# A change to a kernel

A Trainium2 kernel in raw Bass. Each change is traced through the code before it is run; then its result is given, and at the end why.

## The inputs

From the reference program:

~~~python
D_MODEL = 1024
BATCH = 1
SEQ = 512
DEPTH = 1
DEC_BATCH = 1
DEC_SEQ = 32
PAST_LEN = 512
CHUNK = 64
GDN_HEADS = 8
GDN_DK = 128
GDN_DV = 128
GDN_DIM = GDN_HEADS * GDN_DK
GDN_VDIM = GDN_HEADS * GDN_DV
QKV_DIM = 2 * GDN_DIM + GDN_VDIM
CONV_W = 4
LRU_WIDTH = D_MODEL
LRU_BLOCKS = 8
LRU_BW = LRU_WIDTH // LRU_BLOCKS
LRU_C = 8.0
V_END = QKV_DIM
Z_END = V_END + GDN_VDIM
B_END = Z_END + GDN_HEADS
A_END = B_END + GDN_HEADS
LX_END = A_END + LRU_WIDTH
IN_DIM = LX_END + LRU_WIDTH
MIX_DIM = GDN_VDIM + LRU_WIDTH
N_EXPERTS = 64
TOP_K = 8
N_GROUPS = 8
TOPK_GROUPS = 4
EXPERT_FF = 256
SHARED_FF = 256
ROUTED_SCALE = 2.5
MOE_BLOCK = 128
DN_ALPHA = (2.0 * DEPTH) ** 0.25
DN_BETA = (8.0 * DEPTH) ** -0.25
LN_EPS = 1e-5
RMS_EPS = 1e-6
kernel_name = 'hybrid_gdn_rglru_moe_stream_step'
~~~

The reference program's inputs, by name, type and shape:

~~~text
x_prompt: float32 [1, 512, 1024]
x_sample: float32 [1, 32, 1024]
state_gdn_conv: float32 [1, 1, 3, 3072]
state_gdn: float32 [1, 1, 8, 128, 128]
state_lru_conv: float32 [1, 1, 3, 1024]
state_lru: float32 [1, 1, 1024]
w_in: float32 [1, 1024, 6160]
gdn_conv_w: float32 [1, 4, 3072]
gdn_a_log: float32 [1, 8]
gdn_dt_bias: float32 [1, 8]
gdn_norm_w: float32 [1, 128]
lru_conv_w: float32 [1, 4, 1024]
lru_conv_b: float32 [1, 1024]
lru_wa: float32 [1, 8, 128, 128]
lru_ba: float32 [1, 1024]
lru_wx: float32 [1, 8, 128, 128]
lru_bx: float32 [1, 1024]
lru_lambda: float32 [1, 1024]
w_out: float32 [1, 2048, 1024]
ln1_g: float32 [1, 1024]
ln1_b: float32 [1, 1024]
router_w: float32 [1, 1024, 64]
router_bias: float32 [1, 64]
exp_w_gate: float32 [1, 64, 1024, 256]
exp_w_up: float32 [1, 64, 1024, 256]
exp_w_down: float32 [1, 64, 256, 1024]
sh_w_gate: float32 [1, 1024, 256]
sh_w_up: float32 [1, 1024, 256]
sh_w_down: float32 [1, 256, 1024]
ln2_g: float32 [1, 1024]
ln2_b: float32 [1, 1024]
~~~

## The kernel

This version passes the check below. Parts that the changes do not touch are left out, as marked.

~~~python
import functools
from contextlib import ExitStack
import numpy as np
import concourse.bass as bass
from concourse import mybir
F32 = mybir.dt.float32
BF16 = mybir.dt.bfloat16
I32 = mybir.dt.int32
U32 = mybir.dt.uint32
F32R = mybir.dt.float32r
ALU = mybir.AluOpType
ACT = mybir.ActivationFunctionType
AX = mybir.AxisListType
P = 128
D = 1024
# ... lines 16 to 18 left out
DC = D // P
TILES = SEQ // P
# ... lines 21 to 27 left out
TW = S0 + DEC + 1
HALF = TW // 2
RW = TW + GAP
NE = 64
TOPK = 8
NG = 8
TOPG = 4
GE = NE // NG
FF = 256
# ... lines 37 to 42 stand in the diff
ALPHA = 2.0 ** 0.25
LN_EPS = 1e-5
RMS_EPS = 1e-6
# ... lines 46 to 50 left out
for _name, _n in (("ident", P), ("tri", P), ("before", P), ("ones", P), ("experts", NE), ("valid", TILES + 1), ("row", 1), ("ln_eps", 1), ("over", TILES + 1),
# ... lines 52 to 65 left out
    def __init__(self, engine, sem, base=0):
        self.engine, self.sem, self.n, self.base = engine, sem, 0, base
# ... lines 68 to 73 left out
    def link(self, instruction):
        self.done(instruction).wait()
# ... lines 76 to 79 left out
        at, n = self.table[name]
# ... lines 81 to 99 left out
class Memory:
    def __init__(self, nc, ctx):
# ... lines 102 to 107 left out
        self.ids = self.sbuf(ctx, "slot_ids", NE * 4, U32)
# ... lines 109 to 111 left out
        self.sums = [*(self.carve(self.kept_wide, D * i, D) for i in range(TILES)), self.carve(self.kept_rows, 0, D)]
        self.sums_begun = [ctx.enter_context(nc.semaphore(f"residual_{n}_loaded")) for n in range(TILES + 1)]
        self.norm_loaded = ctx.enter_context(nc.semaphore("last_norm_loaded"))
        self.w_out_begun = ctx.enter_context(nc.semaphore("w_out_first_loaded"))
        self.cleared = ctx.enter_context(nc.semaphore("table_cleared"))
        self.bank = [ctx.enter_context(nc.psum_tensor(f"bank{i}", [P, 512], F32)) for i in range(8)]
    def sbuf(self, ctx, name, words, dt=F32):
        return ctx.enter_context(self.nc.sbuf_tensor(name, [P, words], dt))
# ... lines 120 to 128 left out
    def shared_weights(self, ctx):
# ... lines 130 to 134 left out
        self.rows = [self.carve(self.zt, D * i, D) for i in range(ROWS)]
        self.rows_gathered = [ctx.enter_context(self.nc.semaphore(f"rows_gathered_{i}")) for i in range(ROWS)]
        self.gu_loaded, self.dn_loaded = ([ctx.enter_context(self.nc.semaphore(f"expert_{n}_loaded_{i}"))
                                           for i in range(RAW)] for n in ("gate_up", "down"))
# ... lines 139 to 145 left out
def projection_stage(nc, mem, dram):
    with ExitStack() as ctx:
        def sem(name):
            return ctx.enter_context(nc.semaphore(name))
        C, PR = mem.consts, mem.params
        carve = mem.carve
        def take(name, *dims, dt=F32):
            return carve(mem.sbuf(ctx, name, int(np.prod(dims)), dt), 0, *dims)
        w_raw = [carve(mem.w_out_first, DC * P * i, DC, P) for i in range(2)]
        w_hi = [take(f"w_hi{i}", DC, P, dt=F32R) for i in range(2)]
        w_lo = [take(f"w_lo{i}", DC, P, dt=F32R) for i in range(2)]
        x_hi, x_lo = take("x_hi", DC, TW, dt=F32R), take("x_lo", DC, TW, dt=F32R)
        t_r = carve(mem.kept_wide, 0, DC, TW)
        raw = [carve(mem.kept_rows, RW * i, RW) for i in range(4)]
        conv = [take(f"conv{i}", TW) for i in range(2)]
# ... lines 161 to 163 left out
        x_t, mult = zt, zt
# ... lines 165 to 182 left out
        s_xhi, s_xlo = sem("x_hi_ready"), sem("x_lo_ready")
# ... lines 184 to 200 left out
        empty = mem.ids[:, :].bitcast(F32).rearrange("p (e c) -> p e c", c=4)
        block = ctx.enter_context(nc.Block())
        @block.sync
        def _(sp):
# ... lines 205 to 212 left out
            for half in range(2):
                ks = slice(4 * half, 4 * half + 4)
# ... lines 215 to 224 left out
            for chunk in range(TILES + 1):
                sp.dma_start(table[chunk], mem.ids[:, :]).then_inc(mem.cleared, 16)
# ... lines 227 to 239 left out
        def project(pe, n, j, first=False):
# ... lines 241 to 244 left out
            for half in range(2):
                out = mem.bank[2 * (j % 2) + half][:, 0:HALF]
                at = slice(half * HALF, (half + 1) * HALF)
                for k in range(DC):
                    if isinstance(n, int) and n == 0 and half == 0:
                        pe.wait_ge(s_xlo, k + 1)
# ... lines 251 to 308 left out
        def _(act):
# ... lines 310 to 345 left out
            for k in range(DC):
                act.wait_ge(s_x[k // 4], 16)
                nc.scalar.activation(x_hi[:, k, :], x_t[:, k, :], ACT.Copy).then_inc(s_xhi, 1)
# ... lines 349 to 398 left out
        def _(dve):
            steps = Steps(dve, s_v)
            def split(m):
                if m < NCH:
                    dve.wait_ge(s_whi, m + 1)
                    nc.vector.tensor_tensor(w_lo[m % 2], w_raw[m % 2], w_hi[m % 2], ALU.subtract).then_inc(s_wlo, 1)
# ... lines 405 to 449 left out
            for k in range(DC):
                dve.wait_ge(s_xhi, k + 1)
                nc.vector.tensor_tensor(x_lo[:, k, :], x_t[:, k, :], x_hi[:, k, :], ALU.subtract).then_inc(s_xlo, 1)
# ... lines 453 to 513 left out
def delta_rule_stage(nc, mem, dram, spent):
    with ExitStack() as ctx:
        def sem(name):
            return ctx.enter_context(nc.semaphore(name))
        C, PR = mem.consts, mem.params
# ... lines 519 to 553 left out
        s_xt, s_xc = sem("inverse_turned"), sem("inverse_ready")
# ... lines 555 to 606 left out
        def _(pe):
            def sums(t):
# ... lines 609 to 645 left out
            def with_k(t, which, first_bank, read, done):
                w = tiles[t][2]
                k, other = columns(t)[1], columns(t)[which]
                for g, hs in groups:
                    pe.wait_ge(read, 2 * t + g + 1)
# ... lines 651 to 669 left out
                            last = nc.tensor.transpose(out, left, C("ident")[0:w, 0:w])
# ... lines 671 to 681 left out
                            last = nc.tensor.transpose(out, left, C("ident")[0:w, 0:w])
                    last.then_inc(s_px, 1)
            def turn_inverse(t, level):
                w = tiles[t][2]
                xt = x_inv_t[t % 2]
                for q, _ in pairs:
# ... lines 688 to 691 left out
                    last.then_inc(s_xt, 1)
# ... lines 693 to 743 left out
            def on_state(t, which, done, read=None):
# ... lines 745 to 750 left out
                for g, hs in groups:
                    if read:
                        pe.wait_ge(read, 2 * t + g + 1)
# ... lines 754 to 850 left out
        def _(act):
# ... lines 852 to 875 left out
            def decays(t):
                w = tiles[t][2]
                for g, hs in groups:
# ... lines 879 to 881 left out
                    for h in range(4):
                        rows = in_bank(row_banks(t) + g, w, w)[:, h, :] if t < TILES else few(6, 0)[:, 4 * g + h, :]
# ... lines 884 to 913 left out
            def copy_inverse(t, level):
                w = tiles[t][2]
                for q, hs in pairs:
                    act.wait_ge(s_xt, turned_steps(t, level, q))
# ... lines 918 to 945 left out
        def _(pool):
# ... lines 947 to 969 left out
            def log_decays(t):
# ... lines 971 to 973 left out
                pool.tensor_tensor(rg[0:w, :, 0:w], C("tri")[0:w, 0:w].unsqueeze(1).to_broadcast([w, H, w]),
                                   g_[0:w, t, :].unsqueeze(2).to_broadcast([w, H, w]), ALU.mult).then_inc(s_rg, 1)
# ... lines 976 to 1003 left out
        def _(dve):
# ... lines 1005 to 1051 left out
            def few_step(n):
# ... lines 1053 to 1058 left out
                if n % 2 == 0:
# ... lines 1060 to 1063 left out
                    if not level:
                        dve.wait_ge(s_p_few, 1)
                        nc.vector.tensor_tensor(x_inv_few[0:DEC], eye_few, joined_few[0:DEC], ALU.subtract)
                else:
                    dve.wait_ge(s_px_few, level + 1)
                    if 0 < level < levels_few - 1:
                        nc.vector.tensor_tensor(x_inv_few[0:DEC], x_inv_few[0:DEC], few(7, 0), ALU.subtract)
                    nc.vector.tensor_tensor(x_inv_t_few[0:DEC], x_inv_t_few[0:DEC] if level else eye_few, few(7, 1),
                                            ALU.subtract).then_inc(s_x_few, 1)
# ... lines 1073 to 1088 left out
            def join(t, level):
                w = tiles[t][2]
                xt = x_inv_t[t % 2]
                eye = C("ident")[0:w, 0:w].unsqueeze(1).to_broadcast([w, 2, w])
# ... lines 1093 to 1098 left out
                for q, hs in pairs:
                    if not level:
                        dve.wait_ge(s_p, inverse_steps(t, level, q))
                        nc.vector.tensor_tensor(x_inv[0:w, hs, 0:w], eye, joined[0:w, hs, 0:w], ALU.subtract)
                    dve.wait_ge(s_px, inverse_steps(t, level, q))
                    nc.vector.tensor_tensor(xt[0:w, hs, 0:w], xt[0:w, hs, 0:w] if level else eye,
                                            inverse_bank(t, q, w), ALU.subtract).then_inc(s_x, 1)
# ... lines 1106 to 1139 left out
            def scale_o(t):
                w, out = tiles[t][2], of_state(t)[3]
                nc.vector.tensor_tensor(out[0:w], out[0:w], o_rs[t // TILES][0:w].unsqueeze(2).to_broadcast([w, H, P]),
# ... lines 1143 to 1149 left out
            nc.vector.tensor_tensor(egd, gtot, gsum, ALU.subtract).then_inc(s_left, 1)
            nc.vector.tensor_copy(ident_b[:, :], C("ident"))
            nc.vector.tensor_copy(future_b[:, :].rearrange("p (h i) -> p h i", h=4),
                                  mem.delta_consts("future").unsqueeze(1).to_broadcast([P, 4, P])).then_inc(s_setup, 1)
# ... lines 1154 to 1187 left out
ROWS = 3
# ... lines 1189 to 1197 left out
def read_tokens(pool, dram, into, index):
    return pool.indirect_dma_start(out=into, out_offset=None, in_=dram["h1"],
                                   in_offset=bass.IndirectOffsetOnAxis(ap=index, axis=0),
                                   bounds_check=T - 1, oob_is_err=False)
class Routing:
    def __init__(self, mem):
        at = 0
        def take(*dims):
            nonlocal at
            view = mem.carve(mem.routing, at, *dims)
            at += int(np.prod(dims))
            return view
        self.chosen = mem.carve(mem.chosen, 0, TILES + 1, NE)
        self.ids = mem.carve(mem.ids, 0, NE, 4)
        self.extra_expert, self.extra_chunk = (take(P).bitcast(I32) for _ in range(2))
        self.n_extra = take(2).bitcast(I32)
        self.count, self.n, self.upto, self.first, self.begun = (take(NE) for _ in range(5))
        self.over = take(NE, TILES)
        self.extra_col = take(2)
def layer_norm(nc, steps, x, stats, gain, bias):
    for i in range(2):
        last = nc.vector.bn_stats(stats[:, 6 * i:6 * i + 6], x[:, 512 * i:512 * i + 512])
    steps.link(last)
    steps.link(nc.vector.bn_aggr(stats[:, 12:14], stats[:, 0:12]))
    steps.done(nc.vector.scalar_tensor_tensor(x, x, stats[:, 12:13], gain, ALU.subtract, ALU.mult))
# ... lines 1223 to 1228 left out
def mixing_stage(nc, mem, dram, route, spent, ctx, work):
    def sem(name):
        return ctx.enter_context(nc.semaphore(name))
    C, PR = mem.consts, mem.params
# ... lines 1233 to 1239 left out
    at = 0
    def take(*dims):
        nonlocal at
        view = carve(work, at, *dims)
        at += int(np.prod(dims))
        return view
    w_gu, h1_t, ln = take(DC, 2 * FF), take(DC, TW), take(2, D)
    w_dn, w_router = carve(mem.states, 0, FC, D), take(DC, NE)
    state = [carve(mem.states, H * P * i, H, P) for i in range(2)]
    mixed = h1_t
    act_g, hidden_t = [take(TW - 2 * P) for _ in range(2)], take(FC, TW)
    stats, biased, masked = take(32), take(NE), take(NE)
    scores = [take(NE) for _ in range(2)]
    best, group, group_best, group_f = take(NG, 8), take(NG), take(NG), take(NG)
    group_i, top_i = take(8).bitcast(U32), take(8).bitcast(U32)
    group_eq, group_on, penalty, top_v, total = take(NG, TOPG), take(NG), take(NG), take(8), take(2)
    expert, weight, rank = take(TOPK), take(TOPK), take(TOPK)
    hot, hot_s = take(TOPK, NE), take(TOPK, NE)
    entry_f = take(TILES + 1, TOPK, 4)
# ... lines 1259 to 1264 stand in the diff
    s_sh, s_ln, s_dnw = sem("shared_loaded"), sem("norm_loaded"), sem("shared_down_loaded")
    s_state, s_stored = sem("last_states_ready"), sem("states_stored")
    s_x = [sem(f"x_loaded_{t}") for t in range(TILES + 1)]
    s_copied, s_turned = sem("mix_copied"), sem("mix_turned")
    s_mix, s_x1, s_h1, s_ht, s_htr = sem("mixed"), sem("mix_read"), sem("h1_ready"), sem("h1_transposed"), sem("h1_t_ready")
    s_scored, s_sc, s_gu, s_g, s_hid = (sem("scores_ready"), sem("scores_read"), sem("shared_up"),
                                        sem("shared_gate_ready"), sem("shared_hidden"))
    s_dn, s_acc = sem("shared_down"), sem("residual_ready")
    s_h1out = [sem(f"h1_stored_{t}") for t in range(TILES + 1)]
# ... lines 1274 to 1279 stand in the diff
        return slice(tiles[t][1], tiles[t][1] + tiles[t][2])
    def group_columns(g):
        return slice(2 * P, TW - 1) if g == 0 else slice(0, 2 * P)
    def down_pair(i):
        return (4, 0, 4, 2, 4)[i]
    def sync(sp):
# ... lines 1286 to 1304 left out
        def store_h1(i):
            t, w = ORDER[i], tiles[ORDER[i]][2]
            sp.wait_ge(s_h1, i + 1)
            sp.dma_start(dram["h1"][P * t:P * t + w, :], h1[t][0:w]).then_inc(s_h1out[t], 16)
        for i in range(len(GROUPS[0])):
            store_h1(i)
        sp.wait_ge(s_mix, 2 * DC)
# ... lines 1312 to 1314 left out
            store_h1(i)
        for i, t in enumerate(ORDER):
# ... lines 1317 to 1323 stand in the diff
                if n >= 2:
                    pe.wait_ge(s_copied, n - 1)
# ... lines 1326 to 1332 left out
            if fs[-1] == 2 * DC - 1:
                last.then_inc(s_mix, 1)
        def turn_mixed(i):
# ... lines 1336 to 1339 left out
            for d in range(DC):
                last = nc.tensor.transpose(mem.bank[2 + d // 4][0:w, P * (d % 4):P * (d % 4) + P],
                                           mixed[:, d, columns(t)], C("ident"))
            last.then_inc(s_turned, 1)
        def turn_h1(i):
# ... lines 1345 to 1350 left out
            for k in range(DC):
                last = nc.tensor.transpose(mem.bank[4 + k // 4][:, P * (k % 4):P * (k % 4) + w],
                                           h1[t][0:w, P * k:P * k + P], C("ident")[0:w, 0:w])
# ... lines 1354 to 1365 left out
        def ranks(i):
# ... lines 1367 to 1369 left out
            for other in range(i + 1):
                last = nc.tensor.matmul(mem.bank[7][:, 0:NE], before_b[:, :] if other == i else ones_b[:, :],
                                        route.chosen[:, ORDER[other], :], start=(other == 0), stop=(other == i))
# ... lines 1373 to 1389 left out
        def shared_down(i):
# ... lines 1391 to 1395 left out
            elif i in (2, 4):
                pe.wait_ge(s_acc, i - 1)
# ... lines 1398 to 1401 left out
            last.then_inc(s_dn, 1)
        def count():
            pe.wait_ge(s_sc, TILES + 1)
            for t in range(TILES + 1):
# ... lines 1406 to 1413 stand in the diff
            last.then_inc(s_extra_row, 1)
        halves = (range(0, DC), range(DC, 2 * DC))
# ... lines 1416 to 1455 left out
        ranks(4)
        count()
# ... lines 1458 to 1465 stand in the diff
            cols = group_columns(g)
            act.wait_ge(s_mix, n + 1)
            nc.scalar.activation(mixed[:, d, cols], mem.bank[d % 2][:, 0:cols.stop - cols.start], ACT.Copy)\
# ... lines 1469 to 1510 left out
        gate(2)
        gate(3)
# ... lines 1513 to 1524 stand in the diff
            sc, bi, ma = scores[i % 2][0:w], biased[0:w], masked[0:w]
            experts = C("experts")[0:w]
# ... lines 1527 to 1535 left out
            steps.link(nc.vector.tensor_tensor(
                group_eq[0:w], experts[:, 0:NG].unsqueeze(2).to_broadcast([w, NG, TOPG]),
                group_f[0:w, 0:TOPG].unsqueeze(1).to_broadcast([w, NG, TOPG]), ALU.is_equal))
# ... lines 1539 to 1541 left out
            steps.link(nc.vector.tensor_tensor(by_group[1], by_group[0],
                                               group_on[0:w].unsqueeze(2).to_broadcast([w, NG, GE]), ALU.mult))
            steps.link(nc.vector.tensor_tensor(by_group[1], by_group[1],
                                               penalty[0:w].unsqueeze(2).to_broadcast([w, NG, GE]), ALU.add))
# ... lines 1546 to 1548 left out
            steps.link(nc.vector.tensor_tensor(
                hot[0:w], experts.unsqueeze(1).to_broadcast([w, TOPK, NE]),
                expert[0:w].unsqueeze(2).to_broadcast([w, TOPK, NE]), ALU.is_equal))
            steps.link(nc.vector.tensor_reduce(ma, hot[0:w].rearrange("p j e -> p e j"), AX.X, ALU.add))
            nc.vector.tensor_copy(route.chosen[0:w, t, :], ma).then_inc(s_sel, 1)
            steps.link(nc.vector.tensor_tensor(hot_s[0:w], hot[0:w], sc.unsqueeze(1).to_broadcast([w, TOPK, NE]),
# ... lines 1555 to 1557 left out
            steps.link(nc.vector.reciprocal(total[0:w, 1:2], total[0:w, 0:1]))
            steps.link(nc.vector.tensor_scalar(entry_f[0:w, t, :, 2], weight[0:w], total[0:w, 1:2],
                                               SCALE, ALU.mult, ALU.mult))
# ... lines 1561 to 1572 stand in the diff
            dve.wait_ge(s_turned, i + 1)
            for n in range(2):
                half = h1[t][0:w, 512 * n:512 * n + 512]
# ... lines 1576 to 1579 left out
        def shared_hidden(u):
            cols = group_columns(u // FC)
            dve.wait_ge(s_g, u + 1)
            dve.wait_ge(s_gu, 2 * u + 2)
            nc.vector.tensor_tensor(hidden_t[:, u % FC, cols], act_g[u % 2][:, 0:cols.stop - cols.start],
                                    mem.bank[2 * (u % 2) + 1][:, 0:cols.stop - cols.start], ALU.mult)\
                .then_inc(s_hid, 1)
        def add_shared(i):
            t, w = ORDER[i], tiles[ORDER[i]][2]
            dve.wait_ge(s_dn, i + 1)
            dve.wait_ge(s_h1out[t], 16)
# ... lines 1591 to 1594 left out
            last.then_inc(s_acc, 1)
        def list_extra():
            r = route
            dve.wait_ge(s_count, 1)
            steps.link(nc.vector.tensor_copy(r.count, mem.bank[6][:, NE:2 * NE]))
            steps.link(nc.vector.tensor_tensor(r.over, r.count.unsqueeze(2).to_broadcast([P, NE, TILES]),
                                               C("over")[:, 1:].unsqueeze(1).to_broadcast([P, NE, TILES]), ALU.is_gt))
            steps.link(nc.vector.tensor_reduce(r.n, r.over, AX.X, ALU.add))
# ... lines 1603 to 1605 left out
            steps.link(nc.vector.tensor_tensor(r.first, r.upto, r.n, ALU.subtract))
            steps.link(nc.vector.tensor_scalar(r.n, r.upto, C("row"), None, ALU.is_le))
            steps.link(nc.vector.tensor_reduce(r.extra_col[:, 0:1], r.n, AX.X, ALU.add))
            steps.link(nc.vector.tensor_scalar(r.extra_col[:, 0:1], r.extra_col[:, 0:1], NE - 1.0, None, ALU.min))
            steps.link(nc.vector.tensor_scalar(r.begun, r.first, C("row"), None, ALU.is_le))
            steps.link(nc.vector.tensor_tensor(r.begun, r.begun, r.first, ALU.mult))
            steps.link(nc.vector.tensor_reduce(r.extra_col[:, 1:2], r.begun, AX.X, ALU.max))
            steps.link(nc.vector.scalar_tensor_tensor(r.extra_col[:, 1:2], C("row"), 1.0, r.extra_col[:, 1:2],
                                                      ALU.add, ALU.subtract))
            nc.vector.tensor_scalar(r.extra_col[:, 1:2], r.extra_col[:, 1:2], float(TILES), None, ALU.min)\
                .then_inc(s_extra, 1)
        for i, bank in enumerate((6, 4)):
# ... lines 1618 to 1635 left out
        shared_hidden(0)
        choose(3)
        place(3)
        shared_hidden(1)
# ... lines 1640 to 1651 stand in the diff
    def gpsimd(pool):
        pool.sem_clear(spent)
# ... lines 1654 to 1659 stand in the diff
                                        out_offset=bass.IndirectOffsetOnAxis(ap=dest[0:w, t, j:j + 1], axis=0),
                                        in_=entry[0:w, t, j, :], in_offset=None, bounds_check=RANKS * NE - 1,
                                        oob_is_err=False).then_inc(s_listed, 16)
# ... lines 1663 to 1676 stand in the diff
    C = mem.consts
    carve = mem.carve
    def take(name, *dims, dt=F32):
        return carve(mem.sbuf(ctx, name, int(np.prod(dims)), dt), 0, *dims)
    w_gu, w_dn = mem.w_gu, mem.w_dn
    w_hi, w_lo, x_hi, x_lo = [], [], [], []
    for i in range(2):
        w_hi.append(take(f"gate_up_hi{i}", W_GU, dt=F32R))
        w_lo.append(take(f"gate_up_lo{i}", W_GU, dt=F32R))
        x_hi.append(take(f"rows_hi{i}", DC, P, dt=F32R))
        x_lo.append(take(f"rows_lo{i}", DC, P, dt=F32R))
    rows = mem.rows
    act_g, hidden = (carve(mem.zt, D * ROWS + FF * i, FF) for i in range(2))
    hidden_t = carve(mem.zt, D * ROWS + 2 * FF, FC, P)
    y = [carve(mem.lru, D * i, D) for i in range(Y_ROWS)]
    x_t = carve(rows[1], 0, DC, P)
    extra_ids = ctx.enter_context(nc.sbuf_tensor("extra_ids", [P, 4], U32))
    ids = route.ids
    weight = mem.ids[:, :].bitcast(F32).rearrange("p (e c) -> p e c", c=4)
    extra_weight = extra_ids[:, 2:3].bitcast(F32)
    s_gu_w, s_dn_w = mem.gu_loaded, mem.dn_loaded
    s_whi, s_wlo = sem("weights_hi_ready"), sem("weights_lo_ready")
    s_rows = mem.rows_gathered
    s_xt, s_xhi, s_xlo = sem("row_halves_transposed"), sem("row_halves_hi_ready"), sem("row_halves_lo_ready")
# ... lines 1701 to 1704 left out
    s_xfree, s_xload, s_xrows, s_xrt, s_xtr = (sem("extra_buffers_free"), sem("extra_loaded"), sem("extra_rows_gathered"),
                                               sem("extra_rows_transposed"), sem("extra_rows_t_ready"))
    s_xgu, s_xg, s_xhid, s_xhdt, s_xhdr = (sem("extra_up_ready"), sem("extra_gate_ready"), sem("extra_hidden_ready"),
# ... lines 1708 to 1714 stand in the diff
    def extra_blocks(engine, body, n=None):
        if n is None:
            n = extra_count(engine)
# ... lines 1718 to 1727 left out
    def in_fours(bank):
        return bank[:, :].rearrange("p (k i) -> p k i", k=4)
# ... lines 1730 to 1735 left out
    def split_first_lo(q):
        nc.vector.wait_ge(s_whi, q + 1)
        nc.vector.tensor_tensor(quarter(w_lo[0], q), quarter(w_gu[0], q), quarter(w_hi[0], q),
                                ALU.subtract).then_inc(s_wlo, 1)
    def sync(sp):
# ... lines 1741 to 1748 left out
        def load_residual(n):
            t, _, w, _, _ = combine_order()[n]
            sp.dma_start(mem.sums[n][0:w], dram["residual"][P * t:P * t + w, :]).then_inc(mem.sums_begun[n], 16)
        sp.wait_ge(s_mixed_stored, 16 * (TILES + 1))
# ... lines 1753 to 1759 left out
        def extra(i):
            e = sp.value_load(route.extra_expert[0:1, bass.ds(i, 1)], min_val=0, max_val=NE - 1)
            c = sp.value_load(route.extra_chunk[0:1, bass.ds(i, 1)], min_val=1, max_val=TILES)
# ... lines 1763 to 1770 left out
        extra_blocks(sp, extra)
    def gpsimd(pool):
# ... lines 1773 to 1776 left out
        def gather(b):
            if b >= NE:
                return
            pool.wait_ge(s_xt, 2 * (b - ROWS) + 2)
            read_tokens(pool, dram, rows[b % ROWS], ids[:, b, 0:1]).then_inc(s_rows[b % ROWS], 16)
        def scatter(b):
            pool.wait_ge(s_y0, b + 1)
            pool.wait_ge(s_y1, b + 1)
            write_rows(y[b % Y_ROWS], ids[:, b, 1:2]).then_inc(s_out[b % Y_ROWS], 16)
        for b in range(ROWS, 2 * ROWS):
            gather(b)
        for b in range(NE):
            scatter(b)
            gather(b + 2 * ROWS)
# ... lines 1791 to 1794 left out
        def extra(i):
            pool.wait_ge(s_xload, i * 48 + 48)
            pool.sem_inc(mem.passed, 1)
            read_tokens(pool, dram, rows[0], extra_ids[:, 0:1]).then_inc(s_xrows, 16)
            pool.wait_ge(s_xy0, i + 1)
            pool.sem_inc(mem.passed, 1)
            pool.wait_ge(s_xy1, i + 1)
            pool.sem_inc(mem.passed, 1)
            write_rows(y[0], extra_ids[:, 1:2]).then_inc(s_xout, 16)
# ... lines 1804 to 1823 stand in the diff
                pe.wait_ge(s_hid, b - 1)
            for k in range(DC):
                if b == 0 and k % 2 == 0:
# ... lines 1827 to 1832 stand in the diff
                last = nc.tensor.matmul(out, x_lo[i][:, k, :], w_hi[i][:, at], start=False, stop=(k == DC - 1))
            last.then_inc(s_gu, 1)
        def transpose_hidden(b):
# ... lines 1836 to 1838 left out
            for c in range(FC):
                last = nc.tensor.transpose(mem.bank[6][:, P * c:P * c + P], hidden[:, P * c:P * c + P], C("ident"))
            last.then_inc(s_hdt, 1)
        def down(b):
            pe.wait_ge(s_hdr, b + 1)
            pe.wait_ge(s_dn_w[b % RAW], 16 * (b // RAW + 1))
            for n, (read, done) in enumerate(((s_y0, s_dn0), (s_y1, s_dn1))):
                if b:
                    pe.wait_ge(read, b)
                for c in range(FC):
                    last = nc.tensor.matmul(mem.bank[4 + n][:, :], hidden_t[:, c, :],
# ... lines 1850 to 1860 stand in the diff
        down(NE - 1)
        def extra(i):
            pe.wait_ge(s_xrows, i * 16 + 16)
            pe.sem_inc(mem.passed, 1)
            for h in range(2):
                for k in range(4):
                    at = P * (4 * h + k)
                    last = nc.tensor.transpose(mem.bank[h][:, P * k:P * k + P], rows[0][:, at:at + P], C("ident"))
# ... lines 1869 to 1877 left out
            for c in range(FC):
                last = nc.tensor.transpose(mem.bank[6][:, P * c:P * c + P], hidden[:, P * c:P * c + P], C("ident"))
# ... lines 1880 to 1887 left out
        extra_blocks(pe, extra)
    def scalar(act):
# ... lines 1890 to 1897 left out
        def read_rows(b):
# ... lines 1899 to 1902 left out
            for h in range(2):
                act.wait_ge(s_xt, 2 * b + h + 1)
                nc.scalar.activation(x_hi[b % 2][:, 4 * h:4 * h + 4, :], in_fours(mem.bank[h]), ACT.Copy)\
                    .then_inc(s_xhi, 1)
        def write_y(b):
            act.wait_ge(s_dn0, b + 1)
            if b >= Y_ROWS:
                act.wait_ge(s_out[b % Y_ROWS], 16 * (b // Y_ROWS))
            nc.scalar.activation(y[b % Y_ROWS][:, 0:512], mem.bank[4][:, :], ACT.Copy, scale=weight[:, b, 2:3])\
                .then_inc(s_y0, 1)
        read_rows(0)
# ... lines 1914 to 1919 stand in the diff
                act.wait_ge(s_hid, b)
            nc.scalar.activation(act_g, mem.bank[2 + b % 2][:, 0:FF], ACT.Silu).then_inc(s_g, 1)
# ... lines 1922 to 1927 left out
        def extra(i):
            act.wait_ge(s_xrt, i + 1)
            act.sem_inc(mem.passed, 1)
            for h in range(2):
                last = nc.scalar.activation(x_t[:, 4 * h:4 * h + 4, :], in_fours(mem.bank[h]), ACT.Copy)
# ... lines 1933 to 1939 left out
        extra_blocks(act, extra)
    def vector(dve):
        def split(b, u):
            if b >= NE:
                return
# ... lines 1945 to 1966 stand in the diff
            dve.wait_ge(s_g, b + 1)
            if b:
                dve.wait_ge(s_hdt, b)
            nc.vector.tensor_tensor(hidden, act_g, mem.bank[2 + b % 2][:, FF:2 * FF], ALU.mult).then_inc(s_hid, 1)
            split_rows(b + 1)
# ... lines 1972 to 1981 left out
        def extra(i):
# ... lines 1983 to 1989 left out
            dve.wait_ge(s_xdn, i + 1)
            dve.sem_inc(mem.passed, 1)
# ... lines 1992 to 1998 stand in the diff
            mixing = mixing_stage(nc, mem, dram, route, spent, ctx, work)
        experts = expert_stage(nc, mem, dram, route, ctx, mixing)
        block = ctx.enter_context(nc.Block())
        @block.sync
        def _(sp):
            mixing["sync"](sp)
# ... lines 2005 to 2011 stand in the diff
            mixing["scalar"](act, experts["first_hi"])
# ... lines 2013 to 2019 stand in the diff
            mixing["gpsimd"](pool)
            experts["gpsimd"](pool)
def combine_stage(nc, mem, dram, route):
    with ExitStack() as ctx:
        def sem(name):
            return ctx.enter_context(nc.semaphore(name))
        def take(name, *dims):
            return mem.carve(mem.sbuf(ctx, name, int(np.prod(dims))), 0, *dims)
        C = mem.consts
        n_got, last_n = 4, TILES
        got = [take(f"expert_rows{i}", TOPK, D) for i in range(n_got)]
        acc = mem.sums
        dense = got[0][:, 0:2, :]
        ln = mem.carve(mem.w_out_first, 0, 2, D)
        stats = [take(f"stats{i}", 32) for i in range(TILES + 1)]
# ... lines 2035 to 2037 left out
        s_ln, s_acc = mem.norm_loaded, mem.sums_begun
# ... lines 2039 to 2069 left out
        def _(pe):
# ... lines 2071 to 2076 left out
            for n, (_, _, w, _, _) in enumerate(order):
# ... lines 2078 to 2083 left out
                for j in range(by_tensor[n]):
                    wait_piece(pe, n, j)
                    for c in range(2):
                        last = nc.tensor.matmul(mem.bank[2 * (n % 4) + c][0:w, :], C("ident")[0:w, 0:w],
# ... lines 2088 to 2097 left out
        def _(dve):
            steps = Steps(dve, s_v)
            for n, (_, _, w, _, _) in enumerate(order):
                rows, a, st = got[n % n_got], acc[n][0:w], stats[n][0:w]
                final = n == last_n
                def add_row(j):
                    wait_piece(dve, n, j)
                    steps.link(nc.vector.tensor_tensor(a, a, rows[0:w, j, :], ALU.add))
                dve.wait_ge(s_acc[n], 16)
# ... lines 2107 to 2109 left out
                for c in range(2):
                    at = slice(512 * c, 512 * c + 512)
# ... lines 2112 to 2116 left out
                for c in range(2):
                    at = slice(512 * c, 512 * c + 512)
                    if final:
                        steps.link(nc.vector.tensor_tensor(a[:, at], a[:, at], rows[0:w, TOPK - 1, at], ALU.add))
# ... lines 2121 to 2126 left out
                steps.done(nc.vector.scalar_tensor_tensor(a, a, st[:, 12:13], ln[0:w, 0, :], ALU.subtract, ALU.mult))
# ... lines 2128 to 2130 left out
                if final:
                    for c in range(2):
                        at = slice(512 * c, 512 * c + 512)
# ... lines 2134 to 2137 left out
def build(nc, dram):
    with ExitStack() as ctx:
        dram = dict(dram, h1=nc.dram_tensor("h1_rows", (T, D), F32, kind="Internal").ap(),
                    residual=nc.dram_tensor("residual_rows", (T, D), F32, kind="Internal").ap(),
                    slots=nc.dram_tensor("slot_table", (RANKS * NE, 4), U32, kind="Internal").ap(),
                    expert_rows=nc.dram_tensor("expert_rows", (T * TOPK, D), F32, kind="Internal").ap())
        mem = Memory(nc, ctx)
        route = Routing(mem)
        with ExitStack() as front:
# ... lines 2147 to 2152 left out
            mixing_and_experts(nc, mem, dram, route, spent)
        combine_stage(nc, mem, dram, route)
def constant_tables():
# ... lines 2156 to 2158 left out
        at, n = table[name]
        out[:, at:at + n] = value
    p, q = np.arange(P)[:, None], np.arange(P)[None, :]
    put("ident", p == q)
# ... lines 2163 to 2167 left out
    put("experts", np.arange(NE)[None, :])
    t = np.arange(TILES + 1)[None, :]
    put("valid", (p + P * t) < T)
    put("row", p)
    put("ln_eps", LN_EPS)
    put("over", P * t)
# ... lines 2174 to 2180 left out
def kernel(**inputs):
# ... lines 2182 to 2186 left out
    def rows(a):
# ... lines 2188 to 2201 left out
    params = np.concatenate([
# ... lines 2203 to 2206 left out
        rows(x["gdn_dt_bias"][0]), rows(x["gdn_a_log"][0]), x["gdn_norm_w"][0].reshape(P, 1),
        rows(x["router_bias"][0]),
# ... lines 2209 to 2214 left out
    s_dn = x["sh_w_down"][0].reshape(FC, P, D).transpose(1, 0, 2)
# ... lines 2216 to 2229 left out
    dram = {}
    for name, a in ins.items():
        dram[name] = nc.dram_tensor(f"in_{name}", a.shape, mybir.dt.from_np(a.dtype), kind="ExternalInput").ap()
    for name, shape in outs.items():
        dram[name] = nc.dram_tensor(f"out_{name}", shape, F32, kind="ExternalOutput").ap()
    build(nc, dram)
    got = run_bass_kernel_spmd(nc, [{f"in_{k}": v for k, v in ins.items()}], core_ids=[0]).results[0]
    y, tails, states, last = (got[f"out_{n}"] for n in outs)
# ... lines 2238 to 2244 left out
~~~

## The check

Each version is built for the chip and then run in the instruction-level simulator with its race detector on. The run must end, and the outputs must be finite and agree with the reference within bounds. A version can fail by a data race, a semaphore race, a deadlock, NaN or inf, wrong values, a read of memory that it has not written, or a refusal by the build. The simulator fills memory that was never written with NaN and refuses most reads of bytes that still belong to an earlier tile. The race detector takes semaphore waits and drains, with what follows from them, as order. Queue order serves between TensorE's matmuls and transposes, except in the row-tile case below; on another engine it does not order a compute instruction's write after an earlier compute instruction's read, whatever the distance. It also counts as data races, when nothing orders them, two engines on one PSUM bank and 32-partition quadrant, reads included; two matmuls from different row tiles of one tiling mode into one bank and quadrant; and two Pool instructions in which different Q7 cores both read or both write the same 16 partitions, the cores being counted from each operand's start partition. A wait on an engine's compute instruction covers its earlier compute instructions. Most reads of SBUF or PSUM bytes last written under another tensor's name are refused, padding included.

## Change 1, to the kernel above

~~~diff
--- before.py
+++ after.py
@@ -37,6 +37,7 @@
 FC = FF // P
 T = SEQ + DEC
 RANKS = (TILES + 1) * P
+NO_TOKEN = 4096.0
 EXTRA = T * TOPK // (P + 1) + 1
 NO_ROW = 1e9
 SCALE = 2.5
@@ -1259,6 +1260,11 @@
     entry = entry_f.bitcast(U32)
     dest = take(TILES + 1, TOPK).bitcast(U32)
     h1 = [take(D) for _ in range(TILES + 1)]
+    first_rank, first_at = take(ROWS), take(ROWS, 2 * (TILES + 1))
+    first_hot = take(ROWS * (TILES + 1) * P // 2).bitcast(BF16).rearrange("p (e c s) -> p e c s", e=ROWS,
+                                                                          c=2 * (TILES + 1))
+    token_parts = take(TILES + 1).bitcast(BF16).rearrange("p (t c) -> p t c", c=2)
+    first_ids = take(ROWS).bitcast(U32)
     assert at <= n_work
     before_b, ones_b = (keep.enter_context(nc.sbuf_tensor(n, [P, P], BF16)) for n in ("before_bf16", "ones_bf16"))
     s_w = [sem(f"w_out_loaded_{i}") for i in range(5)]
@@ -1274,6 +1280,8 @@
     s_accout = sem("residual_stored")
     s_sel, s_rank, s_placed, s_count = sem("chosen_ready"), sem("ranks_ready"), sem("entries_placed"), sem("experts_counted")
     s_extra, s_extra_row, s_v = sem("extra_blocks"), sem("extra_blocks_rows"), sem("mix_vector_steps")
+    s_first_at = sem("first_ranks_ready")
+    s_first_hot, s_first_sum, s_first_ids = sem("first_slots_marked"), sem("first_tokens_summed"), sem("first_ids_ready")
     s_listed, s_ids, s_extra_listed = sem("entries_listed"), sem("slot_ids_loaded"), sem("extra_blocks_listed")
     tiles = token_tiles()
     def columns(t):
@@ -1317,7 +1325,7 @@
             w = tiles[t][2]
             sp.wait_ge(s_acc, i + 1)
             sp.dma_start(dram["residual"][P * t:P * t + w, :], h1[t][0:w]).then_inc(s_accout, 16)
-    def tensor(pe):
+    def tensor(pe, turn_first_rows):
         def mix(g, d, fs):
             n, cols = DC * g + d, group_columns(g)
             if fs[0] == 0:
@@ -1406,8 +1414,17 @@
                 last = nc.tensor.matmul(mem.bank[6][:, NE:2 * NE], ones_b[:, :], route.chosen[:, t, :],
                                         start=(t == 0), stop=(t == TILES))
             last.then_inc(s_count, 1)
+        def first_tokens():
+            pe.wait_ge(s_first_hot, 1)
+            for e in range(ROWS):
+                for t in range(TILES + 1):
+                    last = nc.tensor.matmul(mem.bank[7][:, NE + 2 * e:NE + 2 * e + 2],
+                                            first_hot[:, e, 2 * t:2 * t + 2, :].rearrange("p c s -> p (c s)"),
+                                            token_parts[:, t, :], start=(t == 0), stop=(t == TILES))
+            last.then_inc(s_first_sum, 1)
         def extra_rows():
             pe.wait_ge(s_extra, 1)
+            pe.wait_ge(s_first_ids, 1)
             for i in range(2):
                 last = nc.tensor.matmul(mem.bank[7][0:1, 2 * P + P * i:3 * P + P * i], route.extra_col[:, i:i + 1],
                                         C("ident"), start=True, stop=True)
@@ -1458,8 +1475,12 @@
         shared_up(3, 1)
         for i in range(TILES + 1):
             shared_down(i)
+            if i == 0:
+                first_tokens()
             if i == 3:
                 extra_rows()
+                pe.wait_ge(s_acc, 2)
+                turn_first_rows()
     def scalar(act, split_first):
         def copy_mixed(n):
             g, d = n // DC, n % DC
@@ -1513,12 +1534,15 @@
         act.wait_ge(s_gu, 4 * FC)
         for q in range(4):
             split_first(q)
-    def vector(dve, split_first):
+    def vector(dve, split_first, split_first_rows):
         steps = Steps(dve, s_v)
         nc.vector.tensor_copy(before_b[:, :], C("before"))
         nc.vector.tensor_copy(ones_b[:, :], C("ones"))
         steps.link(nc.vector.memset(route.chosen, 0.0))
         steps.link(nc.vector.tensor_copy(entry.rearrange("p t j c -> p (t j c)"), C("entries")))
+        nc.vector.tensor_copy(token_parts[:, :, 0], C("row").to_broadcast([P, TILES + 1]))
+        nc.vector.tensor_scalar(token_parts[:, :, 1], C("over"), -NO_TOKEN, None, ALU.add)
+        steps.link(nc.vector.memset(first_at, -NO_TOKEN))
         def choose(i):
             t, w = ORDER[i], tiles[ORDER[i]][2]
             dve.wait_ge(s_sc, i + 1)
@@ -1561,12 +1585,29 @@
         def place(i):
             t, w = ORDER[i], tiles[ORDER[i]][2]
             dve.wait_ge(s_rank, i + 1)
+            steps.link(nc.vector.scalar_tensor_tensor(first_rank[0:w], mem.bank[7][0:w, 0:ROWS], 1.0,
+                                                      masked[0:w, 0:ROWS], ALU.add, ALU.mult))
+            for c in range(2):
+                nc.vector.tensor_scalar(first_at[0:w, :, 2 * t + c], first_rank[0:w], -1.0 - NE * c, None, ALU.add)\
+                    .then_inc(s_first_at, 1)
             steps.link(nc.vector.tensor_tensor(
                 hot_s[0:w], hot[0:w], mem.bank[7][0:w, 0:NE].unsqueeze(1).to_broadcast([w, TOPK, NE]), ALU.mult))
             steps.link(nc.vector.tensor_reduce(rank[0:w], hot_s[0:w], AX.X, ALU.add))
             nc.vector.scalar_tensor_tensor(dest[0:w, t, :], rank[0:w], float(NE), expert[0:w], ALU.mult, ALU.add)\
                 .then_inc(s_placed, 1)
             dve.wait_ge(s_placed, i + 1)
+        def mark_first():
+            dve.wait_ge(s_first_at, 2 * TILES + 2)
+            for e in range(ROWS):
+                last = nc.vector.tensor_tensor(
+                    first_hot[:, e], C("experts").unsqueeze(1).to_broadcast([P, 2 * (TILES + 1), NE]),
+                    first_at[:, e, :].unsqueeze(2).to_broadcast([P, 2 * (TILES + 1), NE]), ALU.is_equal)
+            last.then_inc(s_first_hot, 1)
+        def list_first():
+            dve.wait_ge(s_first_sum, 1)
+            sums = mem.bank[7][:, NE:NE + 2 * ROWS].rearrange("p (e c) -> p e c", c=2)
+            steps.link(nc.vector.tensor_scalar(first_rank, sums[:, :, 0], NO_TOKEN, None, ALU.add))
+            nc.vector.tensor_tensor(first_ids, first_rank, sums[:, :, 1], ALU.add).then_inc(s_first_ids, 1)
         def normalise(i):
             t, w = ORDER[i], tiles[ORDER[i]][2]
             dve.wait_ge(s_x[t], 16)
@@ -1640,12 +1681,16 @@
         choose(4)
         shared_hidden(2)
         place(4)
+        mark_first()
+        shared_hidden(3)
+        list_first()
         list_extra()
-        shared_hidden(3)
         for i in range(TILES + 1):
             add_shared(i)
             if i < TILES:
                 split_first(i)
+            if i == TILES - 1:
+                split_first_rows()
         dve.wait_ge(s_extra_row, 1)
         nc.vector.tensor_copy(route.extra_expert[0:1, :], mem.bank[7][0:1, 2 * P:3 * P])
         nc.vector.tensor_copy(route.extra_chunk[0:1, :], mem.bank[7][0:1, 3 * P:4 * P]).then_inc(s_extra_listed, 1)
@@ -1654,6 +1699,13 @@
         pool.wait_ge(mem.cleared, 16 * (TILES + 1))
         for i, t in enumerate(ORDER):
             w = tiles[t][2]
+            if i == TILES:
+                for other in range(TILES + 1):
+                    pool.wait_ge(s_h1out[other], 16)
+                pool.wait_ge(s_mix, 2 * DC)
+                pool.wait_ge(s_first_ids, 1)
+                for b in range(ROWS):
+                    read_tokens(pool, dram, mem.rows[b], first_ids[:, b:b + 1]).then_inc(mem.rows_gathered[b], 16)
             pool.wait_ge(s_placed, i + 1)
             for j in range(TOPK):
                 pool.indirect_dma_start(out=dram["slots"],
@@ -1663,14 +1715,9 @@
         pool.wait_ge(s_listed, 16 * TOPK * (TILES + 1))
         pool.dma_start(mem.ids[:, :], dram["slots"].rearrange("(c p e) w -> c p (e w)", p=P, e=NE)[0])\
             .then_inc(s_ids, 16)
-        for t in range(TILES + 1):
-            pool.wait_ge(s_h1out[t], 16)
-        pool.wait_ge(s_mix, 2 * DC)
         pool.wait_ge(s_ids, 16)
-        for b in range(ROWS):
-            read_tokens(pool, dram, mem.rows[b], route.ids[:, b, 0:1]).then_inc(mem.rows_gathered[b], 16)
     return dict(sync=sync, tensor=tensor, scalar=scalar, vector=vector, gpsimd=gpsimd, read=s_acc, stored=s_accout,
-                extra=s_extra_listed)
+                extra=s_extra_listed, ids=s_ids)
 def expert_stage(nc, mem, dram, route, ctx, mixed):
     def sem(name):
         return ctx.enter_context(nc.semaphore(name))
@@ -1708,7 +1755,7 @@
                                            sem("extra_hidden_transposed"), sem("extra_hidden_t_ready"))
     s_xdn, s_xy0, s_xy1, s_xout = (sem("extra_down_ready"), sem("extra_y_left_ready"), sem("extra_y_right_ready"),
                                    sem("extra_y_stored"))
-    s_mixed_read, s_mixed_stored, s_extra_listed = mixed["read"], mixed["stored"], mixed["extra"]
+    s_mixed_read, s_mixed_stored, s_extra_listed, s_ids = mixed["read"], mixed["stored"], mixed["extra"], mixed["ids"]
     def extra_count(engine):
         engine.wait_ge(s_extra_listed, 1)
         return engine.value_load(route.n_extra[0:1, 0:1], min_val=0, max_val=EXTRA)
@@ -1804,20 +1851,30 @@
             pool.wait_ge(s_xout, i * 16 + 16)
             pool.sem_inc(s_xfree, 1)
         extra_blocks(pool, extra, n_extra)
+    def transpose_rows(b):
+        if b == NE:
+            return
+        nc.tensor.wait_ge(s_rows[b % ROWS], 16 * (b // ROWS + 1))
+        if b:
+            nc.tensor.wait_ge(s_xlo, 2 * b)
+        for h in range(2):
+            for k in range(4):
+                at = P * (4 * h + k)
+                last = nc.tensor.transpose(mem.bank[h][:, P * k:P * k + P], rows[b % ROWS][:, at:at + P], C("ident"))
+            last.then_inc(s_xt, 1)
+    def split_rows(b):
+        if b >= NE:
+            return
+        for h in range(2):
+            nc.vector.wait_ge(s_xhi, 2 * b + h + 1)
+            at = slice(4 * h, 4 * h + 4)
+            nc.vector.tensor_tensor(x_lo[b % 2][:, at, :], in_fours(mem.bank[h]), x_hi[b % 2][:, at, :],
+                                    ALU.subtract).then_inc(s_xlo, 1)
     def tensor(pe):
-        def transpose_rows(b):
-            if b == NE:
-                return
-            pe.wait_ge(s_rows[b % ROWS], 16 * (b // ROWS + 1))
-            if b:
-                pe.wait_ge(s_xlo, 2 * b)
-            for h in range(2):
-                for k in range(4):
-                    at = P * (4 * h + k)
-                    last = nc.tensor.transpose(mem.bank[h][:, P * k:P * k + P], rows[b % ROWS][:, at:at + P], C("ident"))
-                last.then_inc(s_xt, 1)
         def up(b):
             i = b % 2
+            if b == 0:
+                pe.wait_ge(s_mixed_read, TILES)
             out = mem.bank[2 + i][:, :]
             pe.wait_ge(s_xlo, 2 * b + 2)
             if b >= 2:
@@ -1827,6 +1884,8 @@
                     pe.wait_ge(s_wlo, k // 2 + 1)
                 elif k % 4 == 0:
                     pe.wait_ge(s_wlo, splits(b - 1) + k // 4 + 1)
+                if b == 0 and k == DC // 2:
+                    transpose_rows(1)
                 at = slice(512 * k, 512 * k + 512)
                 nc.tensor.matmul(out, x_hi[i][:, k, :], w_hi[i][:, at], start=(k == 0), stop=False)
                 nc.tensor.matmul(out, x_hi[i][:, k, :], w_lo[i][:, at], start=False, stop=False)
@@ -1850,11 +1909,12 @@
                                             w_dn[b % RAW][:, c, 512 * n:512 * n + 512],
                                             start=(c == 0), stop=(c == FC - 1))
                 last.then_inc(done, 1)
-        transpose_rows(0)
-        pe.wait_ge(s_mixed_read, TILES + 1)
         for b in range(NE):
             up(b)
-            transpose_rows(b + 1)
+            if b:
+                transpose_rows(b + 1)
+            else:
+                pe.wait_ge(s_mixed_read, TILES + 1)
             if b:
                 down(b - 1)
             transpose_hidden(b)
@@ -1914,6 +1974,7 @@
         for u in range(2):
             split(1, u)
         act.wait_ge(s_mixed_stored, 16 * (TILES + 1))
+        act.wait_ge(s_ids, 16)
         for b in range(NE):
             act.wait_ge(s_gu, b + 1)
             if b:
@@ -1945,22 +2006,14 @@
             dve.wait_ge(s_whi, splits(b - 1) + u + 1)
             nc.vector.tensor_tensor(half(w_lo[b % 2], u), half(w_gu[b % RAW], u), half(w_hi[b % 2], u),
                                     ALU.subtract).then_inc(s_wlo, 1)
-        def split_rows(b):
-            if b >= NE:
-                return
-            for h in range(2):
-                dve.wait_ge(s_xhi, 2 * b + h + 1)
-                at = slice(4 * h, 4 * h + 4)
-                nc.vector.tensor_tensor(x_lo[b % 2][:, at, :], in_fours(mem.bank[h]), x_hi[b % 2][:, at, :],
-                                        ALU.subtract).then_inc(s_xlo, 1)
         def write_y(b):
             dve.wait_ge(s_dn1, b + 1)
             if b >= Y_ROWS:
                 dve.wait_ge(s_out[b % Y_ROWS], 16 * (b // Y_ROWS))
             nc.vector.tensor_scalar(y[b % Y_ROWS][:, 512:D], mem.bank[5][:, :], weight[:, b, 2:3], None, ALU.mult)\
                 .then_inc(s_y1, 1)
-        split_rows(0)
         dve.wait_ge(s_mixed_stored, 16 * (TILES + 1))
+        dve.wait_ge(s_ids, 16)
         for u in range(2):
             split(1, u)
         for b in range(NE):
@@ -1992,7 +2045,7 @@
             nc.vector.tensor_scalar(y[0][:, 512:D], mem.bank[5][:, :], extra_weight, None, ALU.mult).then_inc(s_xy1, 1)
         extra_blocks(dve, extra)
     return dict(sync=sync, tensor=tensor, scalar=scalar, vector=vector, gpsimd=gpsimd, first_hi=split_first_hi,
-                first_lo=split_first_lo)
+                first_lo=split_first_lo, turn_first_rows=lambda: transpose_rows(0), split_first_rows=lambda: split_rows(0))
 def mixing_and_experts(nc, mem, dram, route, spent):
     with ExitStack() as ctx:
         with ExitStack() as work:
@@ -2005,7 +2058,7 @@
             experts["sync"](sp)
         @block.tensor
         def _(pe):
-            mixing["tensor"](pe)
+            mixing["tensor"](pe, experts["turn_first_rows"])
             experts["tensor"](pe)
         @block.scalar
         def _(act):
@@ -2013,7 +2066,7 @@
             experts["scalar"](act)
         @block.vector
         def _(dve):
-            mixing["vector"](dve, experts["first_lo"])
+            mixing["vector"](dve, experts["first_lo"], experts["split_first_rows"])
             experts["vector"](dve)
         @block.gpsimd
         def _(pool):
~~~

### Trace

1. Hunks in the diff's order.
- `NO_TOKEN = 4096.0` is a new constant.
- `take` gains `first_rank`, `first_at`, `first_hot`, `token_parts` and `first_ids`: 3 + 30 + 960 + 5 + 3 = 1001 words of `work`.
- New semaphores are `s_first_at`, `s_first_hot`, `s_first_sum` and `s_first_ids`.
- PE gains `first_tokens` (bank 7, columns 64 to 69), a wait in `extra_rows`, and `turn_first_rows()` (banks 0 and 1) after `shared_down(3)` and before `shared_down(4)`.
- DVE fills the new tables, extends `place`, adds `mark_first` and `list_first`, and calls `split_first_rows` after `add_shared(3)`.
- Pool gathers rows 0 to 2 by `first_ids`, before the last tile's scatters.
- The expert stage moves `transpose_rows` and `split_rows`, splits the `s_mixed_read` wait, and adds `s_ids` waits on ACT and DVE.

2. Shapes. `first_hot` has 960 words, so 1920 bf16 = 3 × 10 × 64. `first_hot[:, e, 2t:2t+2, :]` flattens to 128 stationary columns. `token_parts` has 10 bf16 = 5 × 2. The output is [128, 2] fp32 in one bank, which is legal.

3. Values. Is the token exact in bf16? `C("row")` is 0 to 127. `C("over") - 4096` is -4096, -3968, ..., -3584, multiples of 128 needing at most 6 bits. Both are exact. A filled slot gives p + 4096 + 128t - 4096 = p + 128t. An empty slot gives 4096, beyond `T - 1`, so it is skipped under `oob_is_err=False`. An unchosen pair gives -1 or -65 and matches no slot. A chosen rank r gives r for c = 0 and r - 64 for c = 1. Decode rows 32 to 127 keep -4096 from the memset. The values hold.

4. DVE hazards in `place`. Can the next `place` overwrite `first_rank` while the two `tensor_scalar` still read it? The later `steps.link` on `hot_s` waits for a later DVE instruction, which covers them. `s_first_at` gets 2 × 5 = 10, which equals `2 * TILES + 2`. `mark_first` increments on its last of three instructions, and the earlier two are covered.

5. Bank 7. `first_tokens` waits for `s_first_hot`, issued after `place(4)`, whose reads of bank 7 are linked before it. The three groups run one after another, so a later `start=True` clears bits only after the earlier sum is finished; the Trainium skill's PSUM page says that only bits, not data, are cleared. `extra_rows` waits for `s_first_ids`, so it does not collide with DVE's read in `list_first`. This bank is ordered.

6. Deadlock. PE after `shared_down(0)` needs `s_first_hot`; DVE needs `place(4)`, served by `ranks(4)`, issued earlier. `list_first` needs `s_first_sum`, and `shared_hidden(3)` before it needs `shared_up(3, 1)`, also earlier on PE. Pool needs `s_first_ids`. PE's `turn_first_rows` needs the gather and `s_acc` 2. DVE at i = 3 needs `s_xhi` from ACT, which needs `s_xt` from PE. No printed wait closes a cycle.

7. Banks 0 and 1. `down_pair` gives 4, 0, 4, 2, 4. `add_shared(1)` is the last reader of banks 0 and 1, and `s_acc >= 2` covers it. `up(0)` uses bank 2 and waits `s_mixed_read >= 4`, covering `add_shared(3)`. `transpose_rows(1)` inside `up(0)` follows `s_xlo >= 2`. `down(0)` on banks 4 and 5 comes after the wait for 5. These close.

8. What did the old position of `transpose_rows(0)` order? The old queue was: all `shared_down(i)`, then `transpose_rows(0)`, whose gather came after `pool.wait_ge(s_ids, 16)`. ACT's `read_rows(0)` waits `s_xt`, then runs `split(1, u)`, and only after that `act.wait_ge(s_mixed_stored, ...)`. So ACT's writes of `w_hi[1]` stood behind `shared_down(4)` (matmuls complete in program order) and behind all entry scatters (`s_listed`, then `s_ids`).

9. Does `w_hi[1]` share bytes with the mixing work? `mixing_stage` is built inside `with ExitStack() as work`, which closes before `expert_stage` allocates. The passing code lets `split_first` run only after `s_gu` reaches `4 * FC`, which fits `w_hi[0]` lying on the mixing `w_gu`. In words, from one base: `w_hi[0]` 0 to 4096, `w_lo[0]` to 8192, `x_hi[0]` to 9216, `x_lo[0]` to 10240, `w_hi[1]` to 14336, `w_lo[1]` to 18432.

10. Mixing side, with TW near 548 (S0 is left out): `w_gu` to 4096, `h1_t` to about 8480, `ln` to 10528, `w_router` to 11040, `act_g` to 11624, `hidden_t` to 12720, the small tables and `hot`, `hot_s` to about 14218, `entry_f` to about 14378, `dest` to 14418, `h1` from there to about 19538. So `w_hi[1]` covers `hidden_t` and most of `entry_f`, but not `h1`. That fits ACT's `split(1, u)` standing before `s_mixed_stored`, while DVE's, on `w_lo[1]` over `h1`, stands after it. The allocator lines are left out, so the layout is inferred.

11. Now the new order. PE: `shared_down(3)`, `extra_rows`, transposes with `s_xt` 1 and 2, then `shared_down(4)`, which needs `s_acc >= 3` and reads `hidden_t`. ACT: `s_xt >= 2` passes, `read_rows(0)` writes `x_hi[0]` (over `h1_t`'s tail and `ln`, both already read), then `split(1, 0)` and `split(1, 1)` write `w_hi[1]`. No printed wait puts ACT behind `shared_down(4)`; the added `act.wait_ge(s_ids, 16)` stands after the splits.

12. The DMA side of the same bytes. The gather is issued at i = 4, before the last tile's eight scatters, and nothing before it waits for `s_listed`. Those scatters read `entry`, which lies partly under `w_hi[1]`. The DMA page says that DMAs through the same engine are not ordered by queue, and the gather's completion does not show that the last tile's scatters, issued after it, have finished. ACT's `split(1, u)` can then write over `entry` while scatters read it. The opening waits of ACT's `split` are left out; a wait on the loaded weights would order neither access.

13. DVE's `split(1, u)` waits for `s_mixed_stored` and `s_ids`, so `w_lo[1]` is safe. `x_lo[0]` falls on `ln`, last read in `normalise`, earlier on DVE with linked steps between. `first_ids` is read by gathers finished before `x_lo[1]` is written.

14. Space: the 1001 words must fit `n_work`, which is left out, so a refusal by the assert stays a lesser risk.

15. Weighing: arithmetic, banks and semaphore counts hold. The moved transposes take away the order that kept ACT's write of `w_hi[1]` behind `shared_down(4)`, and the moved gathers take away its order behind the last tile's entry scatters. A data race on these SBUF bytes is the forecast, resting on the inferred layout and on unseen waits in `split`.

Verdict before the run: it fails with a data race (chance of passing: 31 in 100).

### Result

The version failed with a data race.

~~~text
RaceCondition: Single-core race (core 0)
WRITE(gate_up_hi1) without proper synchronization with prior op READ(mixing_work) which is PE instruction #4075, but this WRITE is only synchronized with PE instructions through #4072.
Prior Instruction I-6833 :  PE Matmult out=[dt.float32@bank5_set:[[512, 128], [1, 512]]] in=[dt.float32@states_set+512:[[2048, 128], [1, 512]], dt.float32@mixing_work_set+11752:[[20864, 128], [1, 128]]] start_tensor_calc=True stop_tensor_calc=False tile_size=(128, 128) tile_position=(0, 0) 
Current Instruction I-10170 : ACT Activation wait:S[expert_gate_up_loaded_1]>=16 out=[dt.float32r@gate_up_hi1_set:[[4096, 128], [1, 2048]]] in=[dt.float32@kept_wide_set:[[4384, 128], [1, 2048]], 0, 1, 0] func=ActivationFunctionType.Copy  update:S[weights_hi_ready]++1
~~~

## Trying a fix

Step 11 found this: ACT's `split(1, 0)` writes `gate_up_hi1` while PE #4075, the `bank5` matmul of `shared_down(4)`, reads `mixing_work`; ACT's order ends at #4072. The repair supplies both `s_mixed_read` at `TILES + 1` and `s_ids` before the splits, covering step 12's scatters too.

~~~diff
--- before.py
+++ after.py
@@ -1972,8 +1972,9 @@
                 .then_inc(s_y0, 1)
         read_rows(0)
+        act.wait_ge(s_mixed_read, TILES + 1)
+        act.wait_ge(s_ids, 16)
         for u in range(2):
             split(1, u)
         act.wait_ge(s_mixed_stored, 16 * (TILES + 1))
-        act.wait_ge(s_ids, 16)
         for b in range(NE):
             act.wait_ge(s_gu, b + 1)
~~~

`s_mixed_read` reaches 5 only after `add_shared(4)`, hence after `shared_down(4)`; `s_ids` follows every counted scatter. `read_rows(0)` stays before both waits, so `split_first_rows` can still finish and no cycle forms. No space or count changes. The remaining risk is a second race on left-out lines that this one hid, such as the early gather into `mem.rows`; it weighs less than the orders that close. Chance of passing: 84 in 100.

The patched version passed the check.

The run confirms that the added order clears the check; the patched version was not run on a chip. The race is cured. `s_mixed_read` at 5 also waits for `add_shared(4)`, one DVE step more than the PE reads need, and `s_ids` holds `split(1, 0)` too, whose words end below `entry` by the layout of steps 9 and 10. The overlap of ACT's splits with that work is given up. No run tested the two waits apart. No other place to mend shows.

## Why change 1 failed

The deciding rule is the check's: a write needs a semaphore wait or a drain, or what follows from them, to order it after another engine's read of the same bytes. Before the change, `s_xt` gave that order, since `transpose_rows(0)` stood behind every `shared_down`. The Trainium skill's architecture page calls unsynced access by parallel engines a real hazard, so a chip can multiply overwritten `hidden_t`; not run.

The trace in hindsight. The forecast was right. Steps 8 and 11 decided it, and both hold.

Step 10's sums recount: `hidden_t` ends at 12720, `entry_f` at 14378 and `h1` at 19538. TW is 548, since 4384 is 8 × 548.

The message settles that `w_hi[1]` overlaps `hidden_t`, as steps 9 and 10 inferred; its overlap with `entry_f` stays inferred. It also settles the wait doubted in steps 12 and 15, which is on the weight load. Step 14's doubt closes because the build ran: 19538 + 1001 = 20539, within the row of 20864.

Step 12's second race, on `entry`, was never reported. In the patched version the `s_ids` wait precedes the splits, so that pair is ordered whether or not it would have raced.

To carry over. When a producer such as a transpose is moved earlier on its queue, list every consumer that its semaphore releases. Check whether their reads and writes of shared or reused bytes relied on work that used to stand ahead of that producer.
